# A change to a kernel

A Trainium2 kernel in Tile. Each change is traced through the code before it is run; then its result is given, and at the end why.

## The inputs

From the reference program:

~~~python
D_MODEL = 1024
BATCH = 1
SEQ = 512
DEPTH = 1
CHUNK = 128
RET_HEADS = 4
RET_DK = 128
RET_DV = 256
RET_QK_W = RET_HEADS * RET_DK
RET_V_W = RET_HEADS * RET_DV
SGU_GROUPS = 4
SGU_W = 1024
SGU_GW = SGU_W // SGU_GROUPS
D_FF = 2816
CONV_W = 3
ROPE_BASE = 10000.0
EPS = 1e-6
IN_SPLITS = (RET_QK_W, RET_QK_W, RET_V_W, RET_V_W, SGU_W, SGU_W, D_MODEL, D_MODEL)
IN_W = sum(IN_SPLITS)
kernel_name = "hybrid_retention_sgu_convffn_block"
_drawn_inputs = setup_inputs
def setup_inputs(seed: int = 0) -> dict:
    key = jax.random.key(seed)
    ks = jax.random.split(key, 20)
    f32 = jnp.float32
    nrm = lambda k, shape, s: jax.random.normal(k, shape, f32) * s
    gamma0 = 1.0 - 2.0 ** (-5.0 - np.arange(RET_HEADS, dtype=np.float32))
    logit0 = jnp.asarray(np.log(gamma0) - np.log1p(-gamma0), f32)
    return {
        "x": nrm(ks[0], (BATCH, SEQ, D_MODEL), 1.0),
        "g_pre_mix": 1.0 + nrm(ks[1], (D_MODEL,), 0.05),
        "w_in": nrm(ks[2], (D_MODEL, IN_W), D_MODEL ** -0.5),
        "ret_decay_logit": logit0[None, :] + nrm(ks[3], (2, RET_HEADS), 0.1),
        "sgu_ln_g": 1.0 + nrm(ks[4], (SGU_W,), 0.05),
        "sgu_ln_b": nrm(ks[5], (SGU_W,), 0.02),
        "w_spatial": nrm(ks[6], (SGU_GROUPS, CHUNK, CHUNK), CHUNK ** -0.5),
        "b_spatial": nrm(ks[7], (SGU_GROUPS, CHUNK), 0.02),
        "w_ret_o": nrm(ks[8], (RET_V_W, D_MODEL), RET_V_W ** -0.5),
        "w_sgu_o": nrm(ks[9], (SGU_W, D_MODEL), SGU_W ** -0.5),
        "w_out": nrm(ks[10], (D_MODEL, D_MODEL), D_MODEL ** -0.5),
        "g_post_mix": 1.0 + nrm(ks[11], (D_MODEL,), 0.05),
        "g_pre_ffn": 1.0 + nrm(ks[12], (D_MODEL,), 0.05),
        "w_up": nrm(ks[13], (D_MODEL, 2 * D_FF), D_MODEL ** -0.5),
        "conv_w": nrm(ks[14], (CONV_W, 2 * D_FF), CONV_W ** -0.5),
        "conv_b": nrm(ks[15], (2 * D_FF,), 0.02),
        "w_down": nrm(ks[16], (D_FF, D_MODEL), D_FF ** -0.5),
        "g_post_ffn": 1.0 + nrm(ks[17], (D_MODEL,), 0.05),
    }
def setup_inputs(seed=0):
    import zlib
    import numpy as np
    out = dict(_drawn_inputs(seed))
    spreads = {}
    factors = {'sgu_ln_b': 4.193, 'b_spatial': 4.633, 'conv_b': 3.396}
    for name, (base, spread) in spreads.items():
        noise = np.random.default_rng([zlib.crc32(name.encode()), seed]).standard_normal(out[name].shape)
        drawn = base * np.exp(spread * noise) if base else spread * noise
        out[name] = __import__('jax').numpy.asarray(drawn.astype(out[name].dtype))
    for name, factor in factors.items():
        out[name] = (out[name] * factor).astype(out[name].dtype)
    return out
~~~

## The kernel

This version passes the check below. Parts that the changes do not touch are left out, as marked.

~~~python
from contextlib import ExitStack
import numpy as np
import concourse.bass as bass
import concourse.tile as tile
from concourse import mybir
from concourse.masks import make_identity
from concourse._compat import with_exitstack
F32 = mybir.dt.float32
F32R = mybir.dt.float32r
AF = mybir.ActivationFunctionType
ALU = mybir.AluOpType
P = 128
D = 1024
S = 512
NT = S // P
KD = D // P
DFF = 2816
NF = DFF // P
H = 4
DK = 128
DV = 256
EPS = 1e-6
NW = 146
U0, GATE0, GATE1 = 32, 40, 72
LOOK = 4
NBLK = 66
WARM = 12
RES_OUT = 6
DOWN0 = NW - NF
DP = 9
WHOLE = NF - 2 * DP
EAGER = 7
UP0 = DOWN0 - 2 * NF
EARLY = 4
COUPLES = [(i, i + 1) for i in range(4, 20, 2)]
PRE, FFNG, LNG, LNB = 0, 8, 16, 24
CW, CB = 32, 32 + 3 * 2 * NF
DEC = CB + 2 * NF
NPAR = DEC + 8
@with_exitstack
def tile_block(ctx: ExitStack, tc, xT, x, wall, par, cs, wsp, bsp, gpost, gffn, out):
    nc = tc.nc
    sb = ctx.enter_context(tc.tile_pool(name="sb", bufs=1))
    pp = ctx.enter_context(tc.tile_pool(name="pp", bufs=8, space=bass.MemoryType.PSUM))
    dp_ = ctx.enter_context(tc.tile_pool(name="dp", bufs=1, space=bass.MemoryType.DRAM))
    uid = [0]
    def nm(s):
        uid[0] += 1
        return f"{s}_{uid[0]}"
    def blk(dt=F32, n="blk", shape=(P, S)):
        return sb.tile(list(shape), dt, tag="blk", bufs=NBLK, name=nm(n))
    pads = {"hi192": 16, "lo64": 32}
    def pad(n):
        if n in pads:
            const("pad_" + n, [P, pads.pop(n)])
    def hi192(n, dt=F32R):
        pad("hi192")
        return sb.tile([P, S], dt, tag="hi192", bufs=5, name=nm(n))
    def lo64(n, dt=F32R):
        pad("lo64")
        return sb.tile([P, S], dt, tag="lo64", bufs=5, name=nm(n))
    def tmp(n="tmp", shape=(P, S)):
        return sb.tile(list(shape), F32, tag="tmp", bufs=6, name=nm(n))
    def halves(n):
        return [blk(n=n), blk(n=n)]
    def small(n, w, bufs=2):
        return sb.tile([P, w], F32, tag=n, bufs=bufs, name=nm(n))
    def ps(shape=(P, S)):
        return pp.tile(list(shape), F32, tag="ps", name=nm("ps"))
    def const(n, shape):
        return sb.tile(list(shape), F32, tag=n, bufs=1, name=n)
    def copy(o, i):
        return nc.scalar.activation(out=o, in_=i, func=AF.Copy)
    def as32(t):
        return t.bitcast(F32)
    def split(hi, lo, src):
        copy(hi, src)
        nc.vector.tensor_sub(lo, src, as32(hi))
    RES1 = NW - 22 - 44
    RES0 = RES1 - RES_OUT
    FORMS = ("B11", "B21", "T1", "T2", "T3", "T4", "B22")
    units = []
    i = 0
    while i < NW:
        pair = [(f, i) for f in FORMS]
        if U0 <= i < GATE0:
            units += pair
            i += 2
        elif GATE0 <= i < GATE1:
            units += pair[:4] + [("blk", i + 2)] + pair[4:] + [("blk", i + 3)]
            i += 4
        elif i == UP0 + 2 * COUPLES[0][0]:
            for a, b in COUPLES:
                pair = [(f, UP0 + 2 * a) for f in FORMS]
                units += pair[:4] + [("blk", UP0 + 2 * b)] + pair[4:] + [("blk", UP0 + 2 * b + 1)]
            i = UP0 + 2 * COUPLES[-1][1] + 2
        elif i == DOWN0:
            for _ in range(2):
                pairs = [[("q", i + j), ("t", i + j)] for j in range(DP)]
                whole = [[("blk", i + DP)], [("blk", i + DP + 1)]]
                for u in pairs[:4] + whole[:1] + pairs[4:6] + whole[1:] + pairs[6:] if i == DOWN0 else pairs + whole:
                    units += u
                i += DP + WHOLE // 2
        else:
            units.append(("blk", i))
            i += 1
    w_ready, w_pos, w_held, w_raw = {}, [0, 0], [0], {}
    def raw_tile():
        return sb.tile([P, 1024], F32, tag="raw", bufs=4, name=nm("raw"))
    AT_64, AT_192 = 16, 48
    def slot(n, at=0, w=1024):
        return sb.tile([P, 1088], F32R, tag="w4", bufs=9, name=nm(n))[:, at : at + w]
    def w_block(i):
        raw = raw01[i] if i < 2 else raw_tile()
        resident = RES0 <= i < RES1
        if i > 1:
            nc.sync.dma_start(raw, wall[i])
        if resident:
            hi, lo = [], []
            for c in range(2):
                h_, l_ = blk(F32R, "wh"), blk(F32R, "wl")
                split(h_, l_, raw[:, c * S : (c + 1) * S])
                hi.append(h_)
                lo.append(l_)
        else:
            at = AT_192 if i >= DOWN0 else AT_64 if UP0 <= i < UP0 + EARLY else 0
            hi, lo = slot("wh", at), slot("wl", at)
            if i < 2:
                first_blocks(i, hi, lo, raw)
            else:
                with behind():
                    split(hi, lo, raw)
        return hi, lo
    def w_form(form, i):
        if form == "B11":
            a, b = raw_tile(), raw_tile()
            nc.sync.dma_start(a, wall[i])
            nc.sync.dma_start(b, wall[i + 1])
            w_raw["B11"], w_raw["B12"] = a[:, :S], a[:, S:]
            w_raw["B22"], w_raw["B21"] = b[:, :S], b[:, S:]
        elif form == "T1":
            t = raw_tile()
            w_raw["T1"], w_raw["T2"], w_raw["T3"], w_raw["T4"] = t[:, :S], t[:, S:], w_raw["B12"], t[:, S:]
            nc.vector.tensor_add(w_raw["T1"], w_raw["B11"], w_raw["B12"])
            nc.vector.tensor_add(w_raw["T3"], w_raw["B12"], w_raw["B22"])
            nc.gpsimd.tensor_tensor(out=w_raw["T2"], in0=w_raw["T1"], in1=w_raw["B22"], op=ALU.add)
        elif form == "T4":
            nc.gpsimd.tensor_tensor(out=w_raw["T4"], in0=w_raw["T2"], in1=w_raw["B21"], op=ALU.add)
        w = slot("wf", 0, 1088)
        lo, hi = w[:, AT_64 : AT_64 + S], w[:, S + AT_192 : 2 * S + AT_192]
        split(hi, lo, w_raw[form])
        return hi, lo
    def w_down(form, i):
        if form == "q":
            raw = w_raw["q"] = raw_tile()
            nc.sync.dma_start(raw, wall[i])
            raw = raw[:, : 3 * 256]
        else:
            b, raw = w_raw["q"], raw_tile()
            two = "p (n c) -> p n c"
            nc.vector.tensor_tensor(
                out=raw[:, :512].rearrange(two, n=2), in0=b[:, :512].rearrange(two, n=2),
                in1=b[:, None, 768:].to_broadcast([P, 2, 256]), op=ALU.add,
            )
            nc.vector.tensor_add(raw[:, 512:768], raw[:, :256], b[:, 256:512])
            nc.vector.tensor_add(raw[:, 768:], raw[:, 512:768], b[:, 512:768])
        w = 768 if form == "q" else 1024
        at = 0 if form == "q" and (i - DOWN0) % (DP + WHOLE // 2) < 2 else AT_192
        hi, lo = slot("dh", at, w), slot("dl", at, w)
        split(hi, lo, raw)
        return hi, lo
    def w_unit(u):
        return w_block(u[1]) if u[0] == "blk" else (w_down if u[0] in "qt" else w_form)(*u)
    def w_size(u):
        return 2 if u[0] in ("blk", "q", "t") else 1
    def w_get(look=LOOK):
        i = w_pos[0]
        w_pos[0] += 1
        room = 2 * look + (2 if w_size(units[i]) == 2 else 0)
        n = sum(w_size(u) for u in units[i : w_pos[1]])
        while w_pos[1] < len(units) and (w_pos[1] <= i or n + w_size(units[w_pos[1]]) <= max(room, 9 if look == LOOK else 0)):
            u = units[w_pos[1]]
            w_ready[w_pos[1]] = w_unit(u)
            w_pos[1] += 1
            n += w_size(u)
        return w_ready.pop(i)
    def mm3(o, ah, al, bh, bl, start, stop, skip=False):
        nc.tensor.matmul(o, ah, bh, start=start, stop=False, skip_group_check=skip)
        nc.tensor.matmul(o, ah, bl, start=False, stop=False, skip_group_check=skip)
        nc.tensor.matmul(o, al, bh, start=False, stop=stop, skip_group_check=skip)
    part = const("part", [P, NPAR])
    raw01 = [raw_tile() for _ in range(2)]
    x01 = [tmp("xT") for _ in range(2)]
    T0, T1 = slice(0, 256), slice(256, 512)
    PIECES = slice(0, P), slice(P, S), slice(S, 2 * S)
    HALVES = slice(0, S), slice(S, 2 * S)
# ... lines 197 to 207 left out
    warm = blk(n="warm", shape=(P, P))
    nc.vector.memset(warm, 0.0)
    w16 = warm.bitcast(mybir.dt.bfloat16)
    copy(wact, warm[:, 0:16])
    def col(i):
        return part[:, i : i + 1]
    xh, xl, xg = [], [], {}
    def x_high(k, t, f):
        return nc.scalar.activation(out=xh[k][:, f], in_=t[:, f], func=AF.Copy, scale=col(PRE + k))
    def load_x(k):
        xh.append(blk(F32R, "xh"))
        xl.append(blk(F32R, "xl"))
        if k < 2:
            return x01[k]
        t = tmp("xT")
        nc.sync.dma_start(t, xT[k])
        with behind():
            x_high(k, t, slice(0, S))
        return t
    def x_low(k, t, f=slice(0, S)):
        return nc.vector.scalar_tensor_tensor(
            out=xl[k][:, f], in0=t[:, f], scalar=col(PRE + k), in1=as32(xh[k][:, f]), op0=ALU.mult, op1=ALU.subtract
        )
    lasts = []
    def behind():
        both = ExitStack()
        for ins in lasts:
            both.enter_context(tc.issue_after(ins))
        return both
    def first_blocks(i, hi, lo, raw):
        last = {}
        def w_high(f, eng=copy):
            return eng(hi[:, f], raw[:, f])
        def w_low(f):
            return nc.vector.tensor_sub(lo[:, f], raw[:, f], as32(hi[:, f]))
        a, b, c = PIECES
        steps = (
            (x_high, 0, x01[0], T0), (w_high, a, nc.vector.tensor_copy), (w_high, b), (w_low, a), (w_low, b),
            (x_low, 0, x01[0], T0), (x_high, 0, x01[0], T1), (x_low, 0, x01[0], T1), (w_high, c), (w_low, c),
        ) if i == 0 else (
            (x_high, 1, x01[1], slice(0, S)), (x_low, 1, x01[1]),
            (w_high, HALVES[0]), (w_low, HALVES[0]), (w_high, HALVES[1]), (w_low, HALVES[1]),
        )
        for f, *args in steps:
            last[f] = tc.keep_in_program_order(f(*args))
        lasts[:] = last[w_high].ins, last[w_low].ins
    def x_scaled(k, t):
        xg[k] = blk(n="xg")
        nc.scalar.activation(out=xg[k], in_=t, func=AF.Copy, scale=col(PRE + k))
# ... lines 257 to 272 left out
        wh, wl = w_get(1 if k < 4 else LOOK)
# ... lines 274 to 289 left out
    def x_forms(k, a=None, b=None, forms=forms):
        a, b = a or xg[k], b or xg[k + 4]
        s_ = blk(n="xs")
        nc.vector.tensor_sub(s_[:, T0], a[:, T1], b[:, T1])
        nc.vector.tensor_sub(s_[:, T1], s_[:, T0], a[:, T0])
        nc.vector.tensor_sub(a[:, T0], a[:, T0], a[:, T1])
        nc.vector.tensor_add(a[:, T1], b[:, T0], s_[:, T1])
        for names, s_ in (("S1", "S2"), s_), (("S3", "S4"), a):
            h_, l_ = blk(F32R, "sh"), blk(F32R, "sl")
            split(h_, l_, s_)
            for n, t in zip(names, (T0, T1)):
                forms[n].append((h_[:, t], l_[:, t]))
# ... lines 302 to 306 left out
    def rsqrt(o, v, scale, w):
        t = small("rs", 16, 4)
        nc.gpsimd.tensor_scalar(
            out=t[:, :w], in0=v, scalar1=scale, scalar2=EPS, op0=ALU.mult, op1=ALU.add
        )
        nc.gpsimd.tensor_tensor(out=o, in0=t[:, :w], in1=nhalf[:, :w], op=ALU.pow)
# ... lines 313 to 348 left out
    raw = []
    for m in range(8):
        t = blk(n="qkraw")
        if m % 2:
            nc.vector.tensor_copy(t, qk[m])
        else:
            copy(t, qk[m])
        raw.append(t)
    rb = ps()
    for t in range(NT):
        nc.tensor.matmul(
            rb[:, t * P : (t + 1) * P],
            rstd[:, t : t + 1].to_broadcast([P, P]),
            ident,
            start=True,
            stop=True,
        )
    rbc = blk(n="rbc")
# ... lines 367 to 373 left out
    def iota(o, pattern, base, mult):
        nc.gpsimd.iota(
            o, pattern=pattern, base=base, channel_multiplier=mult,
            allow_small_or_imprecise_dtypes=True,
        )
    (dp, dn), (xp, xn) = halves("dd"), halves("xx")
    def clip(o, i, op):
        v.tensor_scalar(out=o, in0=i, scalar1=0.0, scalar2=None, op0=op)
# ... lines 382 to 397 left out
    def powers(o, p, n, h):
        v.tensor_scalar(out=o, in0=p, scalar1=lg[:, h : h + 1], scalar2=None, op0=ALU.mult)
        v.scalar_tensor_tensor(
            out=o, in0=n, scalar=lg[:, 4 + h : 5 + h], in1=o, op0=ALU.mult, op1=ALU.add
        )
        nc.scalar.activation(out=o, in_=o, func=AF.Exp)
        return o
    def rotary(m):
        a, b = blk(n="rot"), tmp("rb")
        v.tensor_mul(a, raw[m], cosr)
        v.tensor_mul(b[0:64], raw[m][64:128], sinr[64:128])
        v.tensor_mul(b[64:128], raw[m][0:64], sinr[0:64])
        v.tensor_add(a, a, b)
        return a
    def parts(src, n, held=True):
        h_, l_ = (hi192(n), lo64(n)) if held else (blk(F32R, n), blk(F32R, n))
        split(h_, l_, src)
        return h_, l_
    hd = {}
    def prep(h):
        k = rotary(4 + h)
        kp = parts(k, "k")
        q = rotary(h)
        qp = parts(q, "q", False)
        xi = powers(tmp("xi"), xp, xn, h)
        v.tensor_mul(q, q, xi)
        hd[h] = [qp, kp, parts(q, "qx"), k]
    def k_rows(h):
        k = hd[h][3]
        p = ps()
        for t in range(NT):
            nc.tensor.transpose(p[:, t * P : (t + 1) * P], k[:, t * P : (t + 1) * P], ident)
        kt = tmp("kt")
        v.tensor_mul(
            kt.rearrange("p (t d) -> p t d", t=NT),
            p.rearrange("p (t d) -> p t d", t=NT),
            zt[:, h, :, None].to_broadcast([P, NT, P]),
        )
        hd[h][3] = parts(kt, "kz")
    def t_group():
        acc = [ps() for _ in range(NT)]
        for kp in range(4):
            wh, wl = w_get()
            for t in range(NT):
                c = slice(t * P, (t + 1) * P)
                for kk in range(2):
                    k = 2 * kp + kk
                    f = slice(kk * S, (kk + 1) * S)
                    nc.tensor.matmul(acc[t], xh[k][:, c], wh[:, f], start=k == 0, stop=False)
                    nc.tensor.matmul(acc[t], xh[k][:, c], wl[:, f], start=False, stop=False)
                    nc.tensor.matmul(acc[t], xl[k][:, c], wh[:, f], start=False, stop=k == KD - 1)
            yield acc
    vh, vl = {}, {}
    def v_evac(acc, nh):
        for t in range(NT):
            h_, l_ = blk(F32R, "vh"), blk(F32R, "vl")
            nc.scalar.activation(out=h_, in_=acc[t], func=AF.Copy, scale=rstd[:, t : t + 1])
            v.scalar_tensor_tensor(
                out=l_, in0=acc[t], scalar=rstd[:, t : t + 1], in1=as32(h_),
                op0=ALU.mult, op1=ALU.subtract,
            )
            vh[t, nh], vl[t, nh] = h_, l_
    prep(0)
    for acc in t_group():
        pass
    v_evac(acc, 0)
    o_sb = {}
    mv = const("mv", [P, NT, H, 2])
    orstd = const("orstd", [P, H, NT])
    def scores(h):
# ... lines 468 to 470 left out
        for c in range(2):
            s = ps()
            n = slice(c * 256, (c + 1) * 256)
            for i in range(2):
                m = slice((2 * c + i) * P, (2 * c + i + 1) * P)
                mm3(s[:, i * 256 : (i + 1) * 256], kh[:, m], kl[:, m], qh[:, n], ql[:, n], True, True)
            m = tmp("sm")
            v.scalar_tensor_tensor(
# ... lines 479 to 482 left out
    def states(h):
        nh, e = h // 2, slice((h % 2) * DV, (h % 2 + 1) * DV)
        kh, kl = hd[h][3]
        s = ps()
        for d in range(2):
            for i in range(2):
                t = 2 * d + i
                c = slice(t * P, (t + 1) * P)
                mm3(s[:, d * DV : (d + 1) * DV], kh[:, c], kl[:, c], vh[t, nh][:, e], vl[t, nh][:, e],
                    i == 0, i == 1)
        return parts(s, "st", False)
    def values(h, sm, st):
        nh, e = h // 2, slice((h % 2) * DV, (h % 2 + 1) * DV)
        xh_, xl_ = hd[h][2]
        for n2 in range(2):
            o = ps()
            for nn in range(2):
                n = 2 * n2 + nn
                oo = o[:, nn * DV : (nn + 1) * DV]
                for i in range(2):
                    c = slice(i * 256 + nn * P, i * 256 + (nn + 1) * P)
                    t = 2 * n2 + i
                    mm3(oo, sm[n2][0][:, c], sm[n2][1][:, c], vh[t, nh][:, e], vl[t, nh][:, e],
                        i == 0, False)
                c = slice(n * P, (n + 1) * P)
                d = slice((1 - n2) * DV, (2 - n2) * DV)
                mm3(oo, xh_[:, c], xl_[:, c], st[0][:, d], st[1][:, d], False, True)
            for nn in range(2):
                n = 2 * n2 + nn
                oo = o[:, nn * DV : (nn + 1) * DV]
                if (n, nh) not in o_sb:
                    o_sb[n, nh] = blk(n="o")
                bs = small("bs", 6, 4)
# ... lines 516 to 528 left out
    srstd = const("srstd", [P, NT])
    def sv_evac(acc, nh):
        for t in range(NT):
            z = blk(n="sv")
            nc.scalar.activation(
                out=z, in_=acc[t], func=AF.Gelu_apprx_tanh, scale=rstd[:, t : t + 1]
            )
            v.bn_stats(out=sst[:, t, nh, :], in_=z)
            svz[t, nh] = z
        if nh == 1:
            for t in range(NT):
                v.bn_aggr(out=smv[:, t, :], in_=sst[:, t].rearrange("p a b -> p (a b)"))
            rsqrt(srstd, smv[:, :, 1], 1.0, NT)
    def sv_norm():
        for t in range(NT):
            for q in range(2):
                z = svz[t, q]
                v.tensor_scalar(
                    out=z, in0=z, scalar1=smv[:, t, 0:1], scalar2=srstd[:, t : t + 1],
                    op0=ALU.subtract, op1=ALU.mult,
                )
    ogh, ogl = [], []
    def transposed(src, hi, lo):
        for f in range(4):
            p = ps()
            for t in range(NT):
                nc.tensor.transpose(p[:, t * P : (t + 1) * P], src[t][:, f * P : (f + 1) * P], ident)
            h_, l_ = blk(F32R, "gh"), blk(F32R, "gl")
            split(h_, l_, p)
            hi.append(h_)
            lo.append(l_)
    def g_evac(acc, nh):
        for t in range(NT):
            g = tmp("g")
            nc.scalar.activation(out=g, in_=acc[t], func=AF.Silu, scale=rstd[:, t : t + 1])
            v.tensor_mul(o_sb[t, nh], o_sb[t, nh], g)
        if nh == 0:
            transposed([o_sb[t, nh] for t in range(NT)], ogh, ogl)
# ... lines 567 to 581 left out
    for h in range(H):
        gen = t_group()
        k_rows(h)
        sm = scores(h)
        acc = next(gen)
        st = states(h)
        next(gen)
        if h + 1 < H:
            prep(h + 1)
        values(h, sm, st)
        for _ in gen:
            pass
        (v_evac, sv_evac, sv_evac, g_evac)[h](acc, (1, 0, 1, 0)[h])
    ones, one = blk(F32R, "ones", (P, P)), blk(n="one", shape=(P, P))
    nc.gpsimd.memset(one, 1.0)
    copy(ones, one)
    nc.sync.dma_start(wst, wsp)
    wst_parts = blk(F32R, "wsth"), blk(F32R, "wstl")
    split(*wst_parts, wst)
    rws = lo64("rws", F32)
    for n, acc in enumerate(t_group()):
        if n < 2:
            for k in (n + 2, n + 6):
                t = tmp("xT")
                nc.gpsimd.dma_start(t, xT[k])
                x_scaled(k, t)
            x_forms(n + 2)
    sv_norm()
    g_evac(acc, 1)
    turned = last_turn()
    def f_block(ah, al, n, between=None):
        wh, wl = w_get()
        o = ps()
        for k in range(n):
            if between and k == n // 2:
                between()
            c = slice(k * P, (k + 1) * P)
            mm3(o, wh[:, c], wl[:, c], ah[k], al[k], k == 0, k == n - 1)
        return o
    class Pair:
        def __init__(self, func, alloc, a=None, scale=None):
            self.func, self.t, self.scale = func, [alloc(), alloc()], scale
            self.h, self.l, self.forms = a or (xh, xl, forms)
            self.b = [ps() for _ in range(3)]
        def product(self, b, act, first, w=None):
            wh, wl = w or w_get()
            o = self.b[b][:, T0]
            for k in range(4):
                c = slice(k * P, (k + 1) * P)
                h_, l_ = act(k)
                for n, (w_, a_) in enumerate(((wh, h_), (wh, l_), (wl, h_))):
                    nc.tensor.matmul(
                        o, w_[:, c], a_, start=first and k == n == 0, stop=k == 3 and n == 2,
                        skip_group_check=True,
                    )
            return o
        def x(self, first, t):
            return lambda k: (self.h[first + k][:, t], self.l[first + k][:, t])
        def s(self, n):
            return lambda k: self.forms[n][k]
        def part1(self):
            c0, c1 = self.t
            o = self.product(0, self.x(0, T0), True)
            copy(c0[:, T0], o)
            o = self.product(1, self.x(4, T0), True)
            v.tensor_add(c0[:, T0], o, c0[:, T0])
            self.product(2, self.s("S1"), True)
            o = self.product(0, self.s("S2"), False)
            copy(c1[:, T0], o)
            if self.scale is not None:
                v.tensor_mul(c0[:, T0], c0[:, T0], self.scale[:, T0])
        def part2(self):
            c0, c1 = self.t
            o = self.product(0, self.s("S3"), False)
            copy(c1[:, T1], o)
            v.tensor_sub(c1[:, T1], self.b[2][:, T0], c1[:, T1])
            self.w = w_get(), w_get()
        def part3(self):
            c0, c1 = self.t
            o = self.product(0, self.x(4, T1), False, self.w[0])
            if self.scale is None:
                copy(c0[:, T1], o)
            else:
                v.tensor_mul(c0[:, T1], o, self.scale[:, T1])
                nc.scalar.activation(out=c0, in_=c0, func=self.func)
            o = self.product(2, self.s("S4"), False, self.w[1])
            v.tensor_sub(c1[:, T0], o, c1[:, T0])
            if self.scale is not None:
                v.tensor_mul(c1, c1, self.scale)
                nc.scalar.activation(out=c1, in_=c1, func=self.func)
    bst = lo64("bst", F32)
    nc.gpsimd.dma_start(bst, bsp.rearrange("g p -> (g p)")[None, :].to_broadcast([P, S]))
    uT, late = [], None
    U_HOMES = [lambda: lo64("u", F32), lambda: hi192("u", F32)] + [lambda: blk(n="u")] * 2 + [lambda: hi192("u", F32)] * 4
    for j in range(KD // 2):
        p = Pair(AF.Gelu_apprx_tanh, lambda: U_HOMES.pop()(), None, rbc)
        with tc.issue_after(turned) if j == 0 else ExitStack():
            p.part1()
        if late:
            late.part3()
        p.part2()
        late = p
        uT += p.t
    yh, yl = [], []
    def mix(j):
        gs = slice((j // 2) * P, (j // 2 + 1) * P)
        add = tmp("add", (P, P))
        v.scalar_tensor_tensor(
            out=add, in0=rws[:, gs], scalar=col(LNB + j), in1=bst[:, gs],
            op0=ALU.mult, op1=ALU.add,
        )
        o = ps()
        for t in range(NT):
            nc.tensor.matmul(
                o[:, t * P : (t + 1) * P],
                svz[t, j // 4][:, (j % 4) * P : (j % 4 + 1) * P],
                wst[:, gs],
                start=True,
                stop=True,
            )
        m = tmp("mix")
        v.scalar_tensor_tensor(
            out=m.rearrange("p (t q) -> p t q", t=NT),
            in0=o.rearrange("p (t q) -> p t q", t=NT),
            scalar=col(LNG + j),
            in1=add[:, None, :].to_broadcast([P, NT, P]),
            op0=ALU.mult,
            op1=ALU.add,
        )
        v.tensor_mul(uT[j], m, uT[j])
# ... lines 712 to 715 left out
    def gated_pair(ah, al, late=None):
        p = Pair(AF.Sigmoid, lambda: tmp("sig"), None, rbc)
        p.part1()
        if late:
            late.part3()
        o = [f_block(ah, al, KD)]
        p.part2()
        o.append(f_block(ah, al, KD, p.part3))
        return zip(o, p.t)
    r = []
    for j in range(KD // 2):
        for o, t in gated_pair(ogh, ogl, late if j == 0 else None):
            b = (lo64("r", F32) if j == 0 else hi192("r", F32) if j < 3 else blk(n="r"))
            v.tensor_mul(b, o, t)
            r.append(b)
# ... lines 731 to 733 left out
    for j in range(KD // 2):
        for i, (o, t) in enumerate(gated_pair(yh, yl)):
            v.tensor_mul(t, o, t)
            nc.gpsimd.tensor_tensor(out=t, in0=t, in1=r[2 * j + i], op=ALU.add)
            h_, l_ = blk(F32R, "mh"), blk(F32R, "ml")
            split(h_, l_, t)
            mh.append(h_)
            ml.append(l_)
    def bcast(src, n):
        t = halves(n)
        for i in range(2):
            nc.gpsimd.dma_start(t[i], src[None, i * S : (i + 1) * S].to_broadcast([P, S]))
        return t
    class Down:
        def __init__(self, ah, al, nk, res):
            self.a, self.nk, self.res = (ah, al), nk, res
            self.acc = [[ps(), ps()] for _ in range(NT)]
            for k in range(nk - res):
                wh, wl = w_get()
                for t in range(NT):
                    for n in range(2):
                        f = slice(n * S, (n + 1) * S)
                        self.mms(t, k, n, wh[:, f], wl[:, f])
            self.held = [w_get() for _ in range(res)]
        def mms(self, t, k, n, bh, bl):
            c = slice(t * P, (t + 1) * P)
            ah, al = self.a[0][k][:, c], self.a[1][k][:, c]
            o = self.acc[t][n]
            nc.tensor.matmul(o, ah, bh, start=k == 0, stop=False)
            nc.tensor.matmul(o, ah, bl, start=False, stop=False)
            nc.tensor.matmul(o, al, bh, start=False, stop=k == self.nk - 1)
        def finish(self, t, n):
            for i, (wh, wl) in enumerate(self.held):
                self.mms(t, self.nk - self.res + i, n, wh[n], wl[n])
            return self.acc[t][n]
    def mean_square(q, i, p):
        j = tmp("junk")
        nc.scalar.activation(out=j, in_=p, func=AF.Square, scale=D ** -0.5, accum_out=q[:, i : i + 1])
    def row_scale(q):
        s_, o = small("qs", 1, 4), small("qr", 1, 4)
        v.scalar_tensor_tensor(
            out=s_, in0=q[:, 0:1], scalar=EPS, in1=q[:, 1:2], op0=ALU.add, op1=ALU.add
        )
        nc.gpsimd.tensor_tensor(out=o, in0=s_, in1=nhalf[:, 0:1], op=ALU.pow)
        return o
# ... lines 779 to 781 left out
    x1 = [[dp_.tile([P, S], F32, tag=f"x1_{t}{n}", name=f"x1_{t}{n}") for n in range(2)] for t in range(NT)]
    for k in range(KD):
        h2h.append(blk(F32R, "h2h"))
        h2l.append(blk(F32R, "h2l"))
    def norms(t, acc):
        xt = halves("x1")
        for n in range(2):
# ... lines 789 to 831 left out
    def h2_rows(t, pf):
        for k in range(KD):
            if t == 0 and k % 2 == 0:
                h2.append(halves("h2"))
            at = (k % 2) * 256 + (t % 2) * P
            nc.scalar.activation(
                out=h2[k // 2][t // 2][:, at : at + P], in_=pf[k], func=AF.Copy, scale=col(FFNG + k)
            )
    early_w, early_o = [], []
    def early(e, q):
        if q == 0:
            early_w.append(w_get(1))
            early_o.append(ps())
        wh, wl = early_w[e]
        f = slice(q * 256, (q + 1) * 256)
        for k in range(KD):
            c = slice(k * P, (k + 1) * P)
            mm3(early_o[e][:, f], wh[:, c], wl[:, c], h2h[k][:, f], h2l[k][:, f], k == 0, k == KD - 1)
    dn_ = Down(mh, ml, KD, RES_OUT)
    zs = {}
    for t in range(NT):
        acc = [dn_.finish(t, 0)]
        if t > 1:
            turn(t - 2, zs[t - 2])
        acc.append(dn_.finish(t, 1))
        zs[t] = norms(t, acc)
    early(0, 0)
    rows2, _ = turn(2, zs[2])
# ... lines 860 to 867 left out
    def conv(o, m):
# ... lines 869 to 872 left out
        v.scalar_tensor_tensor(
            out=c[:, 1:S], in0=o[:, 0 : S - 1], scalar=col(CW + 3 * m), in1=c[:, 1:S],
            op0=ALU.mult, op1=ALU.add,
        )
        v.scalar_tensor_tensor(
            out=c[:, 0 : S - 1], in0=o[:, 1:S], scalar=col(CW + 3 * m + 2), in1=c[:, 0 : S - 1],
            op0=ALU.mult, op1=ALU.add,
        )
        return c
    def gated(ca, cb):
        nc.scalar.activation(out=ca, in_=ca, func=AF.Gelu_apprx_tanh)
        gp.append(blk(n="gp"))
        v.tensor_mul(gp[-1], ca, cb)
    def two_parts(t):
        h_, l_ = blk(F32R, "fh"), blk(F32R, "fl")
        split(h_, l_, t)
        return h_, l_
    firsts = []
    def down_forms(j):
        a, b = gp[2 * j], gp[2 * j + 1]
        if j > 1:
            first = blk(F32R, "fa")
            first = first[:, T0], first[:, T1]
        else:
            if j == 0:
                firsts.extend((hi192("fa"), lo64("fa")))
            first = [t[:, (T0, T1)[j]] for t in firsts]
        split(*first, a[:, T0])
        s_ = blk(n="fs")
        v.tensor_sub(s_[:, T0], a[:, T1], b[:, T1])
        v.tensor_sub(s_[:, T1], s_[:, T0], a[:, T0])
        v.tensor_sub(a[:, T0], a[:, T0], a[:, T1])
        v.tensor_add(a[:, T1], b[:, T0], s_[:, T1])
        sh, sl = two_parts(s_)
        forms_ = dict(zip(("A11", "S1", "S2"), (first, (sh[:, T0], sl[:, T0]), (sh[:, T1], sl[:, T1]))))
        if j > 1:
            for (h_, l_), n in ((two_parts(b), ("A12", "A22")), (two_parts(a), ("S3", "S4"))):
                forms_.update((n, (h_[:, t], l_[:, t])) for n, t in zip(n, (T0, T1)))
        else:
            for (h_, l_), parts_ in (
                ((hi192("fh"), lo64("fl")), (("A12", b, T0), ("S4", a, T1))),
                ((blk(F32R, "fh"), blk(F32R, "fl")), (("S3", a, T0), ("A22", b, T1))),
            ):
                for (n, src, t), to in zip(parts_, (T0, T1)):
                    forms_[n] = h_[:, to], l_[:, to]
                    split(*forms_[n], src[:, t])
        dforms.append(forms_)
    def tile_done(i, o):
        gated(*(conv(t, 2 * i + s_) for s_, t in enumerate(o)))
        if i < COUPLES[-1][1]:
            if i in (7, 11, 13, 17):
                down_forms(len(dforms))
        elif len(dforms) < EAGER:
            down_forms(len(dforms))
    def h2_forms(k):
        (a0, a1), (b0, b1) = h2[k // 2], h2[k // 2 + 2]
        s1, s2 = blk(n="xs"), blk(n="xs")
        v.tensor_sub(s1, a1, b1)
        v.tensor_sub(s2, s1, a0)
        v.tensor_sub(a0, a0, a1)
        v.tensor_add(b0, b0, s2)
        for n, s_ in (("S1", s1), ("S2", s2), ("S3", a0), ("S4", b0)):
            h_, l_ = blk(F32R, "sh"), blk(F32R, "sl")
            split(h_, l_, s_)
            h2forms[n] += [(h_[:, t], l_[:, t]) for t in (T0, T1)]
    couples = dict(COUPLES)
    i = 0
    while i < NF:
        if i in couples:
            p = Pair(None, lambda: tmp("c"), (h2h, h2l, h2forms))
            p.part1()
            o = [f_block(h2h, h2l, KD)]
            p.part2()
            o.append(f_block(h2h, h2l, KD, p.part3))
            tile_done(i, p.t)
            tile_done(i + 1, o)
            i += 2
        else:
            o = []
            for e in (2 * i, 2 * i + 1):
                o.append(early_o[e] if e < EARLY else f_block(h2h, h2l, KD))
            tile_done(i, o)
            for k in {0: (0,), 1: (2,)}.get(i, ()):
                h2_forms(k)
            i += 1
    UNITS = (("q", 0, "A11"), ("q", 2, "A12"), ("q", 1, "S4"), ("t", 0, "S1"), ("t", 2, "S2"), ("t", 1, "S3"), ("t", 3, "A22"))
    M1, M2, M3, M5, M6, M7, M4, M8 = range(8)
    whole = []
    def products(m, j, steps={}, look=LOOK):
        for n, (unit, at, act) in enumerate(UNITS):
            if n in (0, 3):
                wh, wl = w_get(look)
            if j == 0:
                m[n] = ps()
            f = slice(at * 256, (at + 1) * 256)
            ah, al = dforms[j][act]
            for t in range(2):
                c = slice(t * P, (t + 1) * P)
                o = m[n][:, t * 256 : (t + 1) * 256]
                for i, (a_, w_) in enumerate(((ah, wh), (ah, wl), (al, wh))):
                    nc.tensor.matmul(
                        o, a_[:, c], w_[:, f], start=j == t == i == 0,
                        stop=j == DP - 1 and i == 2 and n not in (M2, M3, M4), skip_group_check=True,
                    )
            steps.get(n, lambda: None)()
    def add_whole(m, t, gs, ws, last=False):
        c = slice(t * P, (t + 1) * P)
        for n, b in enumerate(((M2, M3), (M4, M8))[t // 2]):
            o = m[b][:, (t % 2) * 256 : (t % 2 + 1) * 256]
            for g, (wh, wl) in zip(gs, ws):
                for k in range(2):
                    f = slice(k * S + n * 256, k * S + (n + 1) * 256)
                    ah, al = whole[2 * g + k]
                    for i, (a_, w_) in enumerate(((ah, wh), (ah, wl), (al, wh))):
                        nc.tensor.matmul(
                            o, a_[:, c], w_[:, f], start=b == M8 and t == 2 and g == k == i == 0,
                            stop=last and g == gs[-1] and k == 1 and i == 2, skip_group_check=True,
                        )
    m = {}
    m[M8] = ps()
    late = list(range(EAGER, DP))
    c11, c12, c21, c22 = c4 = hi192("c", F32), lo64("c", F32), blk(n="c"), blk(n="c")
    e1, e3, uu, yy = tmp("e1"), tmp("e3"), tmp("uu"), tmp("yy")
    def after6():
        v.tensor_add(uu, m[M6], e1)
        v.tensor_sub(c12, m[M5], uu)
        v.tensor_add(c12, c12, e3)
    def after7():
        v.tensor_add(e1, m[M7], uu)
        v.tensor_sub(yy, m[M5], e1)
        v.tensor_add(c22, c22, yy)
    steps = {
        M1: lambda: copy(e1, m[M1]),
        M2: lambda: v.tensor_add(c11, m[M2], e1),
        M3: lambda: copy(e3, m[M3]),
        M6: after6, M7: after7,
        M4: lambda: v.tensor_add(c21, m[M4], e1),
    }
    for j in range(DP):
        if j < WHOLE:
            whole.append(two_parts(gp[2 * DP + j]))
        if j in (1, 5):
            down_forms(late.pop(0))
        products(m, j, *((steps, LOOK - 1) if j == DP - 1 else ()))
        if j in (3, 5):
            w = w_get()
            for t in range(NT):
                add_whole(m, t, [j // 2 - 1], [w], j == 5)
            if j == 5:
                copy(c22, m[M8])
    gpf = []
    qn = [small("q", 4, 4) for _ in range(NT)]
    zg = []
    def first_share(t):
        zg.append(blk(n="zg"))
        for i in range(2):
            src = c4[2 * (t // 2) + i][:, (t % 2) * 256 : (t % 2 + 1) * 256]
            j = tmp("junk")
            nc.scalar.activation(out=j[:, :256], in_=src, func=AF.Square, scale=D ** -0.5, accum_out=qn[t][:, 2 + i : 3 + i])
            v.tensor_mul(zg[t][:, i * 256 : (i + 1) * 256], src, gpf[0][:, i * 256 : (i + 1) * 256])
        v.tensor_add(qn[t][:, 0:1], qn[t][:, 2:3], qn[t][:, 3:4])
# ... lines 1034 to 1036 left out
    def token(t):
        if not ww:
            ww.extend([w_get(), w_get()])
        xt = halves("x1")
        for n in range(2):
            nc.sync.dma_start(xt[n], x1[t][n])
        add_whole(m, t, (0, 1), ww, True)
        z, zs_ = blk(n="z"), blk(n="zs")
        last, ahead[:] = list(ahead), []
        for i, (b, e) in enumerate((((M2, e1), (M3, xx)), ((M4, uu), (M8, yy)))[t // 2]):
            f, h_ = slice((t % 2) * 256, (t % 2 + 1) * 256), slice(i * 256, (i + 1) * 256)
            s_ = v.tensor_add(z[:, h_], m[b][:, f], e[:, f])
# ... lines 1049 to 1052 left out
            if i == 0:
                v.tensor_mul(zs_[:, h_], z[:, h_], gpf[1][:, h_])
                v.scalar_tensor_tensor(
                    out=qn[t][:, 0:1], in0=qn[t][:, 2:3], scalar=EPS, in1=qn[t][:, 0:1], op0=ALU.add, op1=ALU.add
                )
        sc = small("qr", 1, 4)
# ... lines 1059 to 1062 left out
        v.tensor_add(s_2, qn[t][:, 0:1], qn[t][:, 3:4])
        nc.gpsimd.tensor_tensor(out=sc, in0=s_2, in1=nhalf[:, 0:1], op=ALU.pow)
        v.tensor_mul(zs_[:, h_], z[:, h_], gpf[1][:, h_])
        if last:
# ... lines 1067 to 1069 left out
    def rows(t, xt, zs_, sc, which):
        zt = (zg[t], zs_)
        for i, (a, b) in enumerate(((0, 512), (512, 768), (768, 1024)) if t == NT - 1 else ((0, 512), (512, 1024))):
            if a // S in which:
                f = slice(a % S, a % S + b - a)
                o = zt[a // S][:, f]
                v.scalar_tensor_tensor(
                    out=o, in0=o, scalar=sc, in1=xt[a // S][:, f], op0=ALU.mult, op1=ALU.add
                )
                (nc.sync, nc.scalar)[i % 2].dma_start(out[t, :, a:b], o)
    def after6():
        v.tensor_add(uu, m[M6], e1)
        v.tensor_sub(xx, m[M5], uu)
        token(0)
    def after7():
        v.tensor_add(uu, m[M7], uu)
        v.tensor_sub(yy, m[M5], uu)
    steps = {M1: lambda: copy(e1, m[M1]), M6: after6, M7: after7}
    for j in range(DP):
        products(m, j, steps if j == DP - 1 else {})
        if j == 0:
            gpf.extend((hi192("gpf", F32), lo64("gpf", F32)))
            for i in range(2):
                nc.gpsimd.dma_start(gpf[i], gffn[None, i * S : (i + 1) * S].to_broadcast([P, S]))
        if 1 < j < 2 + NT:
            first_share(j - 2)
    m[M8] = ps()
    for t in (2, 1, 3):
        token(t)
    rows(*ahead, (0, 1))
def _parts(a, n, w):
    k = a.shape[0] // P
    return a.reshape(k, P, n, w).transpose(2, 1, 0, 3).reshape(n, P, k * w)
def _rows(a):
    return a.reshape(a.shape[0] // P, P, a.shape[1])
def _pairs(a):
    return a.reshape(4, 2, P, S).transpose(0, 2, 1, 3).reshape(4, P, 2 * S)
def _inter(a, b):
    return np.stack([a, b], 1).reshape(2 * a.shape[0], *a.shape[1:])
def _two(a):
    b = _parts(a, 8, P).reshape(4, 2, P, 2, S)
    return np.stack([
        np.concatenate([b[:, 0, :, 0], b[:, 1, :, 0]], -1), np.concatenate([b[:, 1, :, 1], b[:, 0, :, 1]], -1),
    ], 1)
def _up(a):
    for i, _ in COUPLES:
        b, c = a[2 * i].reshape(P, 2, S), a[2 * i + 1].reshape(P, 2, S)
        a[2 * i : 2 * i + 2] = np.stack([
            np.concatenate([b[:, 0], c[:, 0]], -1), np.concatenate([c[:, 1], b[:, 1]], -1),
        ])
    return a
def _gates(a, w):
    return np.concatenate([_two(a), _parts(w, 8, P).reshape(4, 2, P, 1024)], 1).reshape(16, P, 1024)
def _quads(a):
    b = a.reshape(DP, 2, P, 2, 256)
    return np.concatenate([b[:, 0, :, 0], b[:, 1, :, 1], b[:, 1, :, 0], b[:, 0, :, 1]], -1)
def _down(a):
    r = 2 * DP * P
    return np.concatenate([
        p for n in range(2) for c in [a[:, n * S : (n + 1) * S]]
        for p in (_quads(c[:r]), c[r:].reshape(WHOLE // 2, 2, P, S).transpose(0, 2, 1, 3).reshape(-1, P, 1024))
    ])
def _cols(a):
    return np.ascontiguousarray(a.reshape(-1, P).T)
def _rope():
    half = DK // 2
    inv = (1.0 / (np.float32(10000.0) ** (np.arange(half, dtype=np.float32) / np.float32(half)))).astype(np.float32)
    ang = (np.arange(S, dtype=np.float32)[None, :] * inv[:, None]).astype(np.float32).astype(np.float64)
    c, s = np.cos(ang), np.sin(ang)
    return np.stack([np.concatenate([c, c]), np.concatenate([s, -s])]).astype(np.float32)
def kernel(**inputs):
# ... lines 1141 to 1179 left out
    args = [
        nc.dram_tensor(n, a.shape, mybir.dt.from_np(a.dtype), kind="ExternalInput").ap()
        for n, a in arrays.items()
    ]
    o = nc.dram_tensor("out", (NT, P, D), F32, kind="ExternalOutput").ap()
# ... lines 1185 to 1189 left out
~~~

## The check

Each version is built for the chip and then run in the instruction-level simulator with its race detector on. The run must end, and the outputs must be finite and agree with the reference within bounds. A version can fail by a data race, a semaphore race, a deadlock, NaN or inf, wrong values, a read of memory that it has not written, or a refusal by the build. The simulator fills memory that was never written with NaN and refuses most reads of bytes that still belong to an earlier tile. Tile gives a tile its slot at its first write; tiles of one tag take their slots in the order in which the code first writes them, while other ready work may be reordered; a deadlock over slots is found when the kernel is built. The race detector takes semaphore waits and drains, with what follows from them, as order. Queue order serves between TensorE's matmuls and transposes, except in the row-tile case below; on another engine it does not order a compute instruction's write after an earlier compute instruction's read, whatever the distance. It also counts as data races, when nothing orders them, two engines on one PSUM bank and 32-partition quadrant, reads included; two matmuls from different row tiles of one tiling mode into one bank and quadrant; and two Pool instructions in which different Q7 cores both read or both write the same 16 partitions, the cores being counted from each operand's start partition. A wait on an engine's compute instruction covers its earlier compute instructions. Most reads of SBUF or PSUM bytes last written under another tensor's name are refused, padding included.

## Change 1, to the kernel above

~~~diff
--- before.py
+++ after.py
@@ -84,7 +84,7 @@
     while i < NW:
         pair = [(f, i) for f in FORMS]
         if U0 <= i < GATE0:
-            units += pair
+            units += [pair[n] for n in (0, 2, 3, 1, 4, 5, 6)] if i == U0 else pair
             i += 2
         elif GATE0 <= i < GATE1:
             units += pair[:4] + [("blk", i + 2)] + pair[4:] + [("blk", i + 3)]
@@ -143,11 +143,14 @@
             w_raw["T1"], w_raw["T2"], w_raw["T3"], w_raw["T4"] = t[:, :S], t[:, S:], w_raw["B12"], t[:, S:]
             nc.vector.tensor_add(w_raw["T1"], w_raw["B11"], w_raw["B12"])
             nc.vector.tensor_add(w_raw["T3"], w_raw["B12"], w_raw["B22"])
-            nc.gpsimd.tensor_tensor(out=w_raw["T2"], in0=w_raw["T1"], in1=w_raw["B22"], op=ALU.add)
+            eng = nc.vector if i < GATE0 or i == UP0 + 2 * COUPLES[0][0] else nc.gpsimd
+            eng.tensor_tensor(out=w_raw["T2"], in0=w_raw["T1"], in1=w_raw["B22"], op=ALU.add)
         elif form == "T4":
-            nc.gpsimd.tensor_tensor(out=w_raw["T4"], in0=w_raw["T2"], in1=w_raw["B21"], op=ALU.add)
+            eng = nc.vector if i < GATE0 else nc.gpsimd
+            eng.tensor_tensor(out=w_raw["T4"], in0=w_raw["T2"], in1=w_raw["B21"], op=ALU.add)
         w = slot("wf", 0, 1088)
-        lo, hi = w[:, AT_64 : AT_64 + S], w[:, S + AT_192 : 2 * S + AT_192]
+        at = S + (AT_64 if i < GATE0 and (form, i) != ("B11", U0) else AT_192)
+        lo, hi = w[:, AT_64 : AT_64 + S], w[:, at : at + S]
         split(hi, lo, w_raw[form])
         return hi, lo
     def w_down(form, i):
@@ -639,15 +642,20 @@
             return lambda k: (self.h[first + k][:, t], self.l[first + k][:, t])
         def s(self, n):
             return lambda k: self.forms[n][k]
-        def part1(self):
+        def part1(self, apart=False):
             c0, c1 = self.t
+            def second():
+                o = self.product(1, self.x(4, T0), True)
+                v.tensor_add(c0[:, T0], o, c0[:, T0])
             o = self.product(0, self.x(0, T0), True)
             copy(c0[:, T0], o)
-            o = self.product(1, self.x(4, T0), True)
-            v.tensor_add(c0[:, T0], o, c0[:, T0])
+            if not apart:
+                second()
             self.product(2, self.s("S1"), True)
             o = self.product(0, self.s("S2"), False)
             copy(c1[:, T0], o)
+            if apart:
+                second()
             if self.scale is not None:
                 v.tensor_mul(c0[:, T0], c0[:, T0], self.scale[:, T0])
         def part2(self):
@@ -676,7 +684,7 @@
     for j in range(KD // 2):
         p = Pair(AF.Gelu_apprx_tanh, lambda: U_HOMES.pop()(), None, rbc)
         with tc.issue_after(turned) if j == 0 else ExitStack():
-            p.part1()
+            p.part1(j == 0)
         if late:
             late.part3()
         p.part2()
@@ -887,16 +895,13 @@
         h_, l_ = blk(F32R, "fh"), blk(F32R, "fl")
         split(h_, l_, t)
         return h_, l_
-    firsts = []
     def down_forms(j):
         a, b = gp[2 * j], gp[2 * j + 1]
-        if j > 1:
+        if j != 1:
             first = blk(F32R, "fa")
             first = first[:, T0], first[:, T1]
         else:
-            if j == 0:
-                firsts.extend((hi192("fa"), lo64("fa")))
-            first = [t[:, (T0, T1)[j]] for t in firsts]
+            first = hi192("fa")[:, T0], lo64("fa")[:, T0]
         split(*first, a[:, T0])
         s_ = blk(n="fs")
         v.tensor_sub(s_[:, T0], a[:, T1], b[:, T1])
@@ -905,7 +910,7 @@
         v.tensor_add(a[:, T1], b[:, T0], s_[:, T1])
         sh, sl = two_parts(s_)
         forms_ = dict(zip(("A11", "S1", "S2"), (first, (sh[:, T0], sl[:, T0]), (sh[:, T1], sl[:, T1]))))
-        if j > 1:
+        if j != 1:
             for (h_, l_), n in ((two_parts(b), ("A12", "A22")), (two_parts(a), ("S3", "S4"))):
                 forms_.update((n, (h_[:, t], l_[:, t])) for n, t in zip(n, (T0, T1)))
         else:
~~~

### Trace

1. The hunks, in order.
- H1: at `i == U0` (32) the unit order becomes B11, T1, T2, B21, T3, T4, B22. Touches `w_get` order and tags `raw`, `w4`.
- H2: the T2 and T4 adds move from GpSimd to VectorE for `i < GATE0`; T2 also for `i == UP0 + 8` = 88.
- H3: `hi` inside the `wf` slot moves from column 560 to 528 for `i < GATE0`, except ("B11", 32).
- H4/H5: `part1(apart)` delays `second()` for j = 0. Touches PSUM `b[1]` and `c0[:, T0]`.
- H6/H7: `down_forms(0)` takes `blk` tiles where it took `hi192`/`lo64`; `firsts` is gone. Touches tags `blk` (66), `hi192` (5), `lo64` (5).

2. H1 with H4: does each product receive its own weight form? With `apart`, the `w_get` calls run: product(0, x(0,T0)) gets B11; product(2, S1) gets T1; product(0, S2) gets T2; `second()` gets B21; `part2` gets T3, then `self.w` = T4, B22. These are the pairings of the old order. The U loop has 4 pairs at i = 32, 34, 36, 38, and `p.part1(j == 0)` matches `i == U0`. All form units have size 1, so prefetch counts are unchanged.

3. H1: is `w_raw["B21"]` alive when split after T1 and T2? It is `b[:, S:]`. T1 writes `t[:, :S]`, and T3 in place over `w_raw["B12"]` = `a[:, S:]`; T2 and T4 write `t[:, S:]`. Nothing writes `b`. The `raw` tiles are still allocated a, b, t: three of four slots. The split of B11 reads `a[:, :S]`, untouched. Tile `b` lives until the B22 split as before.

4. H4: accumulation flags and banks. Bank `b[0]` gets `first=True`, then S2 with `False`; `b[2]` and `b[1]` each open with `True` in their own tile. The Trainium skill, "PSUM — Partial Sum Buffer", says `first_mm` clears bits only in the bank of the output, so moving `b[1]` later cannot disturb `b[0]`. `copy(c0[:, T0], o)` precedes `second()`'s add, and the scale multiply follows it. The `ps` first-write order becomes b0, b2, b1, three of 8 slots with `late` None; `part2` reads `b[2]` after it is written. Sound.

5. H2: legality. All operands are fp32 SBUF slices of `raw` tiles starting at partition 0, legal for `tensor_tensor` on VectorE. T2 now follows the VectorE add that writes T1, and T4 overwrites T2's bytes after the split `tensor_sub` on VectorE read them. The Trainium skill, "VectorE: DVE Perf Modes", warns that a same-engine read after write needs a semaphore; Tile draws these edges from the tile's access history on `t`, and no critical section is involved.

6. H3: bounds. `lo` = columns 16..527, `hi` = 528..1039, inside 1088, disjoint, byte offset 2112. `split(hi, lo, …)` writes both before the matmuls read them. Columns 1040..1087 are never read.

7. H6/H7: values. For j = 0, `first` = two halves of one `blk`; `two_parts(b)` gives A12, A22 and `two_parts(a)` gives S3, S4, after the in-place updates of `a`. For j = 1, `hi192("fa")[:, T0]` is written by `split` and read as A11. All seven names of `UNITS` are filled in both branches.

8. H6/H7: slot counts. Old j = 0: `blk` for fs, sh, sl and 2 for S3/A22, so 4 held; new j = 0: fa, fs, sh, sl, 2, 2, so 7 held. j = 1 holds 4 in both. Three more `blk` slots are held from `down_forms(0)` at i = 7 until `products(m, 0)` of the second pass. `hi192`: fa, fh(j=1), c11, gpf = 4, down from 5; `lo64` likewise. Those tags only relax. The question is whether `blk` has three spare slots.

9. Held through the FFN loop: `h2h`, `h2l` 16, read by every `f_block` to i = 21; `h2forms` 2 calls × 8 = 16, read to the pair at i = 18. `x1` is in DRAM; `xh`, `xl`, `mh`, `ml` and the resident weights have their last printed reads before this loop. `gpost` halves in `norms` are left out. Base 32.

10. Call schedule: `COUPLES[-1][1]` = 19, so `down_forms` runs at i = 7, 11, 13, 17 (j = 0..3), then 19, 20, 21 (j = 4, 5, 6). Each call frees two `gp`.
- i = 7: 8 gp; during j = 0: 32 + 8 + 8 = 48; after: 45.
- i = 11: +4 gp = 49; after j = 1: 51.
- i = 13: 53; after j = 2: 58.
- i = 17: gp 14..17 give 62, of which live gp are 6..17 = 12 (32 + 7 + 4 + 7 + 12 = 62).

11. `down_forms(3)` from 62, new code: fa 63, fs 64, sh 65, sl 66. fs is released after its split: 65. `two_parts(b)`: hi 66; lo needs a 67th slot. `b` is read by `tensor_sub(lo, src, hi)` itself, so it cannot free the slot; `a` awaits `two_parts(a)`, later in write order. The old code from 59: 60, 61, 63, back to 62, 64, b freed 63, 65. That peak of 65 fits `NBLK = 66`, agreeing with the constant; the new peak is 68.

12. Can another tile free first? The `h2forms` tiles are last read by the pair at i = 18, later in the code. That `Pair` uses `tmp("c")`, `ps`, `w4` and `raw`, and `f_block` uses `ps`; none writes a `blk`. The order rule binds only first writes of one tag, and other ready work may be reordered. So step 11 overstated: the stall is not yet a cycle. The stalled `lo` write waits, while the scheduler issues the pair at 18. S1's tiles (sh, sl for two calls, 4 slots) are freed after `product(2, S1)` in `part1`, S2's 4 right after.

13. Does that pair depend on the stalled work? `tmp`: c0, c1 need slots; the `tmp` tiles of i = 16, 17 are released by `gated`, whose gp 16, 17 were written before `down_forms(3)`. `conv` is partly left out. Weights: forms for pair 18 need `split` into `w4` slots freed by earlier matmuls, none tied to `blk`. `ps`: earlier banks are freed by `conv`. No printed line makes `part1` wait on `dforms[3]`, first read in `products`. The shortfall of two slots is covered by four.

14. Later peaks. After j = 3: 67 − 16 = 51 once `h2forms` are gone; gp 18, 19: 53; j = 4: 58; gp 20, j = 5: 64, with transient about 65–67; `h2h`/`h2l` are freed by the `f_block`s at i = 20, 21, which need `ps` and weights: i = 20 holds two banks until `conv`, i = 21 two more, and neither needs `blk`. That frees 16. At the end: forms 7 × 8 + 4 = 60 with `whole` 8 and c21, c22 looks like 70. Recount: j = 0..8 hold 8 × 7 + 4 = 60 all through pass one, since pass two rereads them; `whole` holds 4 × 2 = 8, also reread in `token`; c21, c22 add 2. Total 70. The old total is 57 + 8 + 2 = 67, above 66, against passing code.

15. Resolving 67: j = 1 and old j = 0 hold sh, sl, fh, fl = 4 each, so old is 7 × 7 + 8 = 57. `WHOLE` = 4 gives 8. `c21` is first written only in the M4 step of j = 8, `c22` at j = 5. The forms are all still needed in pass two, so 57 + 8 + 2 = 67 stands if EAGER 7 plus `late` 2 gives nine calls, which it does: j = 0..8, j > 1 being seven calls. `whole` appends for j < 4. The count exceeds 66 by one, so the reading of S-halves is rechecked: j > 1 allocates fa (1), sh, sl (2), 2 + 2 = 7. The surplus cannot be removed from printed lines unless `dforms` or `blk` use differs in omitted lines; it shows the old code at the limit here, with no slack.

16. At that point nothing frees early: forms are released only by pass two, whose `m[n] = ps()` banks need the pass-one steps, and `v.tensor_add(c21, m[M4], e1)` needs a slot. Pass two j = 0 can take banks freed by M1..M7 steps and release forms of j = 0: A11, A12.. progressively, which explains the old 67 for c21. But `down_forms(8)` at j = 5 lies inside pass one: old before c21 is 66 with c22, and 65 plus transients without; new needs 60 + 8 = 68 before `products(m, 8)` can finish, with no release possible, since all 8 banks are held by pass one.

17. Weighing: H1–H5 close. The holding count of 68 `blk` tiles against 66 before pass one ends holds on every schedule, and slot cycles are found at build. The forecast is a deadlock over `blk` slots.

Verdict before the run: it deadlocks (chance of passing: 10 in 100).

### Result

The version deadlocked.

~~~text
DeadlockException: Deadlock detected!
Tile dl_1354_8029 (needed by I-8031, InstTensorTensor from kernel.py::78) is waiting for a slot of tag 'w4' of pool 'sb' (bufs=9); all of that tag's slots are held by dh_1341_7895, dh_1344_7921, dh_1347_7951, dh_1350_7977, dh_1353_8028, dl_1342_7896, dl_1345_7922, dl_1348_7952, dl_1351_7978.
Tile raw_1381_8146 (needed by I-8147, InstDMACopy from kernel.py::159) is waiting for a slot of tag 'raw' of pool 'sb' (bufs=4); all of that tag's slots are held by raw_1352_8026, raw_1363_8071, raw_1366_8079, raw_1372_8106.
Tile ps_1370_8092 (needed by I-8093, InstMatmult from kernel.py::978) is waiting for a slot of tag 'ps' of pool 'pp' (bufs=8); all of that tag's slots are held by ps_1258_7376, ps_1273_7402, ps_1274_7409, ps_1278_7424, ps_1279_7431, ps_1280_7438, ps_1281_7445, ps_1369_8085.
Tile fl_1328_7773 (needed by I-7775, InstTensorTensor from kernel.py::78) is waiting for a slot of tag 'blk' of pool 'sb' (bufs=66); all of that tag's slots are held by fa_1109_6505, fa_1175_6945, fa_1212_7166, fa_1231_7261, fa_1250_7356, fa_1284_7456, fa_1323_7760, fh_1007_5838, fh_1009_5842, fh_1011_5846, fh_1074_6279, fh_1078_6285, fh_1111_6513, fh_1113_6517, fh_1115_6521, fh_1177_6953, fh_1179_6957, fh_1181_6961, fh_1214_7174, fh_1216_7178, fh_1218_7182, fh_1233_7269, fh_1235_7273, fh_1237_7277, fh_1252_7364, fh_1254_7368, fh_1256_7372, fh_1267_7385, fh_1282_7452, fh_1286_7464, fh_1288_746 [cut]
If the tiles on a line above must be live at the same time, raise bufs= for their tag or give some of them another tag.
  line 1190, in kernel: with tile.TileContext(nc) as tc:
~~~

## Trying a fix

Step 17's `blk` overrun is this fault: `fl_1328` is the low half of `two_parts(b)` in `down_forms(8)`; the `blk` list is cut. Forms 0 to 7 hold 53, 52 without form 0's released `fa`; `whole` 8, form 8 four, two `gp`: 66. `j != 1` set it off. Form 8 can use the freed `hi192`/`lo64` room, leaving form 0 in `blk`.

~~~diff
--- before.py
+++ after.py
@@ -892,15 +892,18 @@
         gp.append(blk(n="gp"))
         v.tensor_mul(gp[-1], ca, cb)
-    def two_parts(t):
-        h_, l_ = blk(F32R, "fh"), blk(F32R, "fl")
+    def two_parts(t, held=False):
+        h_, l_ = (hi192("fh"), lo64("fl")) if held else (blk(F32R, "fh"), blk(F32R, "fl"))
         split(h_, l_, t)
         return h_, l_
+    firsts = []
     def down_forms(j):
         a, b = gp[2 * j], gp[2 * j + 1]
-        if j != 1:
+        if j not in (1, DP - 1):
             first = blk(F32R, "fa")
             first = first[:, T0], first[:, T1]
         else:
-            first = hi192("fa")[:, T0], lo64("fa")[:, T0]
+            if j == 1:
+                firsts.extend((hi192("fa"), lo64("fa")))
+            first = [t[:, (T0, T1)[j > 1]] for t in firsts]
         split(*first, a[:, T0])
         s_ = blk(n="fs")
@@ -912,5 +915,5 @@
         forms_ = dict(zip(("A11", "S1", "S2"), (first, (sh[:, T0], sl[:, T0]), (sh[:, T1], sl[:, T1]))))
         if j != 1:
-            for (h_, l_), n in ((two_parts(b), ("A12", "A22")), (two_parts(a), ("S3", "S4"))):
+            for (h_, l_), n in ((two_parts(b, j == DP - 1), ("A12", "A22")), (two_parts(a), ("S3", "S4"))):
                 forms_.update((n, (h_[:, t], l_[:, t])) for n, t in zip(n, (T0, T1)))
         else:
~~~

Form 8 now holds four `blk` tiles, so nine forms and `whole` hold 65, as before the change, and its making peaks at 66. `c22` makes 66; `c21` needs one release, which pass two's first product gives. `hi192` and `lo64` each reach five: `fa`, two forms, one c tile and `gpf`. The stall could still have hidden a run-time fault in the other hunks, or a left-out line could use the spare pair. The identical earlier build makes passing likely. Chance of passing: 85 in 100.

The patched version passed the check.

The run confirms that the late `blk` shortage is gone and that the other hunks, kept whole, pass the check; the patched version was not run on a chip. No identical earlier build is printed, so the forecast had no support from one. The patch cures the fault: form 0 stays in `blk`, and A11, A12 and A22 of form 8 move to `hi192`/`lo64`. It gives up spare room there and ties form 8's A11 to form 1's tiles. Moving form 0's tiles back would be another place to mend, unproven here.

## Why change 1 failed

The rule comes from the check and the message: a tile takes its slot at its first write, tiles of one tag are first written in code order, and `blk` has `bufs=66`. Before the change, three tiles fewer were held for j = 0, so `down_forms(8)` entered at 60 and peaked at exactly 66. Pass two could therefore start releasing forms before `c21` needed its slot. After the change, `fl_1328` has no slot. The A12 product of form 8 reads it, so M2 cannot finish and keeps its bank. `ps_1370`, the M2 tile of pass two, waits for a bank, so pass two cannot release more forms.

On a chip. The build stops while the instructions are being ordered, so no program exists and nothing reaches a chip.

The trace in hindsight. Step 16 decided it, placing the shortage at `down_forms(8)` inside pass one; step 8 gave the three extra slots.

False steps:
- Step 10, "32 + 8 + 8 = 48": the peak is 46, since `fs` and `b` free during the call.
- Step 14, "with transient about 65–67": by the same count `down_forms(5)` starts at 59 and peaks at 65. Its "60 all through pass one" also misses that the first product of pass two can release `fa` of form 0 before pass one ends.
- Step 15, "The surplus cannot be removed from printed lines": pass two's releases cover `c21`, as step 16 then says.
- Step 16, "no release possible, since all 8 banks are held by pass one": pass one holds seven; `ps_1369` is the eighth, and one `fa` was likely freed, which was too little. With that release, the 60 + 8 = 68 of steps 16 and 17 is 67; it reaches 68 only with `a` still live at the last split.
- Step 16, "release forms of j = 0: A11, A12.. progressively, which explains the old 67": in the old code those two forms lie in `hi192`/`lo64`; the first `blk` slots that pass two returns are the two tiles of `two_parts(s_)`, after the S1 and S2 products.

The message settles steps 12 and 13: the shortage at `down_forms(3)` resolved. Steps 9 and 13 rested on the left-out lines of `norms` and `conv`. The patched version's pass shows that no second fault lay behind the deadlock for the check.

To carry over. When a change moves long-lived tiles into a shared pool tag, count that tag's live tiles at each later first write of the tag, transients included, against `bufs`. Where the count exceeds `bufs`, check whether the readers that would free a slot need anything, such as a PSUM bank, that is held by work waiting on that slot.
